# A change to a kernel

A Trainium2 kernel in Tile for eight cores. Each change is traced through the code before it is run; then its result is given, and at the end why.

## The inputs

From the reference program:

~~~python
D_MODEL = 1024
BATCH = 1
SEQ = 512
DEPTH = 2
CHUNK = 64
HEAD_DIM = 64
A_HEADS = 8
A_LEFT_CHUNKS = 8
A_BAND = (A_LEFT_CHUNKS + 1) * CHUNK
REL_CLIP = 128
A_WIDTH = A_HEADS * HEAD_DIM
B_HEADS = 8
B_KV_HEADS = 2
B_WINDOW = 128
B_LEFT_CHUNKS = B_WINDOW // CHUNK - 1
B_BAND = (B_LEFT_CHUNKS + 1) * CHUNK
B_WIDTH = B_HEADS * HEAD_DIM
B_KV_WIDTH = B_KV_HEADS * HEAD_DIM
N_BRANCHES = 2
IN_COLS = 3 * A_WIDTH + B_WIDTH + 2 * B_KV_WIDTH + N_BRANCHES * D_MODEL
D_FF = 2816
N_EXPERTS = 8
TOP_K = 2
D_FF_EXPERT = 1408
N_DENSE = (DEPTH + 1) // 2
N_MOE = DEPTH // 2
EPS = 1e-6
NEG_INF = -1e30
kernel_name = "hybrid_chunk_relpos_swa_sink_moe"
_drawn_inputs = setup_float32
def setup_float32(seed: int = 0) -> dict:
    key = jax.random.key(0)
    ks = jax.random.split(key, 20)
    def nrm(k, shape, scale):
        return jax.random.normal(k, shape, jnp.float32) * scale
    return {
        "x": nrm(ks[0], (BATCH, SEQ, D_MODEL), 1.0),
        "norm_mix": 1.0 + nrm(ks[1], (DEPTH, D_MODEL), 0.05),
        "w_in": nrm(ks[2], (DEPTH, D_MODEL, IN_COLS), D_MODEL ** -0.5),
        "b_gate": nrm(ks[3], (DEPTH, N_BRANCHES * D_MODEL), 0.1),
        "rel_bias": nrm(ks[4], (DEPTH, A_HEADS, 2 * REL_CLIP + 1), 0.1),
        "sinks": nrm(ks[5], (DEPTH, B_HEADS), 0.5),
        "w_branch_a": nrm(ks[6], (DEPTH, A_WIDTH, D_MODEL), A_WIDTH ** -0.5),
        "w_branch_b": nrm(ks[7], (DEPTH, B_WIDTH, D_MODEL), B_WIDTH ** -0.5),
        "w_out": nrm(ks[8], (DEPTH, D_MODEL, D_MODEL), D_MODEL ** -0.5),
        "norm_ffn": 1.0 + nrm(ks[9], (DEPTH, D_MODEL), 0.05),
        "ffn_w_gate": nrm(ks[10], (N_DENSE, D_MODEL, D_FF), D_MODEL ** -0.5),
        "ffn_w_up": nrm(ks[11], (N_DENSE, D_MODEL, D_FF), D_MODEL ** -0.5),
        "ffn_w_down": nrm(ks[12], (N_DENSE, D_FF, D_MODEL), D_FF ** -0.5),
        "w_router": nrm(ks[13], (N_MOE, D_MODEL, N_EXPERTS), D_MODEL ** -0.5),
        "moe_w_gate": nrm(ks[14], (N_MOE, N_EXPERTS, D_MODEL, D_FF_EXPERT), D_MODEL ** -0.5),
        "moe_w_up": nrm(ks[15], (N_MOE, N_EXPERTS, D_MODEL, D_FF_EXPERT), D_MODEL ** -0.5),
        "moe_w_down": nrm(ks[16], (N_MOE, N_EXPERTS, D_FF_EXPERT, D_MODEL), D_FF_EXPERT ** -0.5),
        "norm_final": 1.0 + nrm(ks[17], (D_MODEL,), 0.05),
    }
def setup_float32(seed=0):
    import zlib
    import numpy as np
    out = dict(_drawn_inputs(seed))
    spreads = {}
    factors = {'b_gate': 3.989, 'rel_bias': 2.921, 'sinks': 3.804}
    for name, (base, spread) in spreads.items():
        noise = np.random.default_rng([zlib.crc32(name.encode()), seed]).standard_normal(out[name].shape)
        drawn = base * np.exp(spread * noise) if base else spread * noise
        out[name] = __import__('jax').numpy.asarray(drawn.astype(out[name].dtype))
    for name, factor in factors.items():
        out[name] = (out[name] * factor).astype(out[name].dtype)
    return out
def setup_inputs():
    return {k: jnp.asarray(v).astype(jnp.bfloat16) for k, v in setup_float32(0).items()}
~~~

## The kernel

This version passes the check below.

~~~python
from concourse import mybir, bass
from concourse.masks import make_identity
from concourse.kernels.custom_comms.mesh import tile_mesh_allgather_device, tile_mesh_alltoall_device
BF = mybir.dt.bfloat16
F16 = mybir.dt.float16
F32 = mybir.dt.float32
ACT = mybir.ActivationFunctionType
OP = mybir.AluOpType
AX = mybir.AxisListType
G = [list(range(8))]
W8 = ("core_a", "core_b", "hbm")
C = 160
EPS = 1e-6
NEG = -1e30
def input_shard_spec():
    return {
        "x": (None, W8, None),
        "rel_bias": (None, W8, None),
        "sinks": (None, W8),
        "ffn_w_gate": (None, None, W8),
        "ffn_w_up": (None, None, W8),
        "ffn_w_down": (None, W8, None),
        "moe_w_gate": (None, W8, None, None),
        "moe_w_up": (None, W8, None, None),
        "moe_w_down": (None, W8, None, None),
    }
def kernel(tc, ins, outs):
    nc = tc.nc
    pool, sp = nc.gpsimd, nc.sync
    NOSYNC = mybir.DependencyInfo(mybir.DependencyClass.NoSync, mybir.DependencyReason.DATA)
    SYNC = mybir.DependencyInfo(mybir.DependencyClass.Sync, mybir.DependencyReason.DATA)
    class InOrder:
        def __init__(self, eng):
            self.eng, self.prev = eng, None
        def __getattr__(self, name):
            if name in ("dma_start", "partition_id"):
                return getattr(self.eng, name)
            def call(*a, **k):
                m = getattr(self.eng, name)(*a, **k)
                if not hasattr(m, "ins"):
                    return m
                if self.prev is not None:
                    tc.add_manual_dep(m.ins, self.prev.ins.name, NOSYNC, reason="order")
                self.prev = m
                return m
            return call
    pe, dve, act = InOrder(nc.tensor), InOrder(nc.vector), InOrder(nc.scalar)
    with tc.sbuf_pool(name="wts", bufs=1) as wp, tc.sbuf_pool(name="cst", bufs=1) as cp, \
            tc.sbuf_pool(name="wrk", bufs=1) as sb, tc.psum_pool(name="ps", bufs=8) as pp, \
            tc.tile_pool(name="dr", bufs=1, space=bass.MemoryType.DRAM) as dp:
        def psum(shape=(128, 512), dt=F32):
            return pp.tile(list(shape), dt, name="ps", tag="ps")
        LNEXP = "natural_log_exp_and_others"
        ARS = "abs_reciprocal_sqrt_and_small"
        pid = sp.partition_id()
        xs = cp.tile([64, 1024], BF, name="xs")
        act.dma_start(out=xs[:], in_=ins["x"][0])
        act.preload_act_table_set(ARS)
        gst0 = cp.tile([16, 128], BF, name="gst0")
        gstg = cp.tile([28, 128], BF, name="gstg")
        act.dma_start(out=gst0[:], in_=ins["norm_mix"].rearrange("l (k p) -> (l k) p", p=128))
        act.dma_start(out=gstg[0:16], in_=ins["norm_ffn"].rearrange("l (k p) -> (l k) p", p=128))
        act.dma_start(out=gstg[16:24], in_=ins["norm_final"].rearrange("(k p) -> k p", p=128))
        wqk, wv, wgt, wab, wo = [], [], [], [], []
        hist = []
        anchor = [None]
        depth = [4]
        def ld(out, in_):
            d = sp.dma_start(out=out, in_=in_)
            if len(hist) >= depth[0]:
                tc.add_manual_dep(d.ins, hist[-depth[0]].ins.name, SYNC, reason="pace")
            if hist:
                tc.add_manual_dep(d.ins, hist[-1].ins.name, NOSYNC, reason="order")
            if anchor[0] is not None:
                tc.add_manual_dep(d.ins, anchor[0].ins.name, SYNC, reason="window")
                anchor[0] = None
            hist.append(d)
        def load_qkv(l, part=(0, 6)):
            if part[0] == 0:
                wqk.append(wp.tile([128, 8, 256], BF, name=f"wqk{l}", tag="wqk"))
                wv.append(wp.tile([128, 8, 128], BF, name=f"wv{l}", tag="wv"))
            win = ins["w_in"][l].rearrange("(k p) c -> p k c", p=128)
            for t, c0, src in (
                (wqk[l], 0, pid * 64), (wqk[l], 64, pid * 64 + 1536),
                (wqk[l], 128, pid * 64 + 512), (wqk[l], 192, (pid // 4) * 64 + 2048),
                (wv[l], 0, pid * 64 + 1024), (wv[l], 64, (pid // 4) * 64 + 2176),
            )[part[0]:part[1]]:
                ld(t[:, :, c0:c0 + 64], win[:, :, bass.ds(src, 64)])
        def load_g(l):
            wgt.append(wp.tile([128, 8, 256], BF, name=f"wgt{l}", tag="wgt"))
            win = ins["w_in"][l].rearrange("(k p) c -> p k c", p=128)
            for b in range(2):
                for h in range(2):
                    ld(wgt[l][:, 4 * h:4 * h + 4, b * 128:(b + 1) * 128], win[:, 4 * h:4 * h + 4, bass.ds(pid * 128 + (2304 + b * 1024), 128)])
        def load_ab(l):
            wab.append(wp.tile([128, 8, 1024], BF, name=f"wab{l}", tag="wab"))
            for h in range(4):
                for b, n in ((0, "w_branch_a"), (1, "w_branch_b")):
                    ld(wab[l][64 * b:64 * b + 64, 2 * h:2 * h + 2], ins[n][l].rearrange("(r p) d -> p r d", p=64)[:, 2 * h:2 * h + 2])
        def load_o(l, hs):
            if len(wo) <= l:
                wo.append(wp.tile([128, 8, 1024], BF, name=f"wo{l}", tag="wo"))
            for h in hs:
                ld(wo[l][:, h:h + 1], ins["w_out"][l].rearrange("(k p) d -> p k d", p=128)[:, h:h + 1])
        ffw = wp.tile([128, 11 * 1024], BF, name="ffw", tag="ffmd")
        fg = ffw[:, 0:2816].rearrange("p (k c) -> p k c", k=8)
        fu = ffw[:, 2816:5632].rearrange("p (k c) -> p k c", k=8)
        fd = ffw[:, 5632:8704].rearrange("p (k c) -> p k c", k=3)
        def load_fgu():
            for h in range(2):
                for t, n in ((fg, "ffn_w_gate"), (fu, "ffn_w_up")):
                    ld(t[:, 4 * h:4 * h + 4], ins[n][0].rearrange("(k p) c -> p k c", p=128)[:, 4 * h:4 * h + 4])
        def load_fd():
            ld(fd[:, 0:1], ins["ffn_w_down"][0, 0:128].rearrange("(f p) d -> p f d", p=128))
            ld(fd[:, 1:2], ins["ffn_w_down"][0, 128:256].rearrange("(f p) d -> p f d", p=128))
            ld(fd[0:96, 2], ins["ffn_w_down"][0, 256:352])
        mg = wp.tile([128, 8, 1408], BF, name="mg")
        mu = wp.tile([128, 8, 1408], BF, name="mu")
        def load_gu(ch):
            for n, t in (("moe_w_gate", mg), ("moe_w_up", mu)):
                a, b = ((0, 256), (256, 512), (512, 768), (768, 1024), (1024, 1408))[ch]
                for h in range(2):
                    ld(t[:, 4 * h:4 * h + 4, a:b], ins[n][0, 0].rearrange("(k p) c -> p k c", p=128)[:, 4 * h:4 * h + 4, a:b])
        def load_md():
            md = wp.tile([128, 11, 1024], BF, name="md", tag="ffmd")
            mdv = ins["moe_w_down"][0, 0].rearrange("(k p) c -> p k c", p=128)
            for f in range(0, 11, 2):
                ld(md[:, f:f + 2], mdv[:, f:f + 2]) if f < 10 else ld(md[:, 10:11], mdv[:, 10:11])
            return md
        load_qkv(0, (0, 4))
        idb = cp.tile([128, 128], BF, name="idb")
        make_identity(nc, idb[:])
        rbt = cp.tile([1, 2, 257], BF, name="rbt")
        pool.dma_start(out=rbt[:], in_=ins["rel_bias"].rearrange("l o c -> o l c"))
        snk = cp.tile([128, 2], BF, name="snk")
        pool.dma_start(out=snk[:], in_=ins["sinks"].rearrange("l o -> o l").to_broadcast([128, 2]))
        ones = cp.tile([128, 128], BF, name="ones")
        dve.memset(ones[:], 1.0)
        epst = cp.tile([128, 1], F32, name="epst")
        dve.memset(epst[:], EPS)
        wz = cp.tile([128, 512], BF, name="wz")
        dve.memset(wz[:], 0.0)
        def warm(n, cols=512):
            if n:
                ps = psum()
                for _ in range(n):
                    pe.matmul(ps[:, 0:cols], ones[:], wz[:, 0:cols], start=True, stop=True, skip_group_check=True)
        xT = [sb.tile([128, 4, 64], F32, name=f"xT{c}", bufs=2) for c in range(2)]
        xps = psum((128, 8, 64), BF)
        gps0 = psum((128, 16), BF)
        gn = cp.tile([128, 44], F32, name="gn")
        bh = cp.tile([128, 4], F32, name="bh")
        def rel_tables():
            crow = cp.tile([1, 2, 128], BF, name="crow")
            extt = cp.tile([1, 2, 384], BF, name="extt")
            d_ = dve.tensor_copy(extt[:, :, 0:257], rbt[:])
            for l in range(2):
                d_ = dve.tensor_copy(extt[:, l, 257:384], rbt[:, l, 256:257].to_broadcast([1, 127]))
                d_ = dve.tensor_copy(crow[:, l], rbt[:, l, 256:257].to_broadcast([1, 128]))
            dT = cp.tile([128, 2, 256], BF, name="dT")
            with nc.allow_non_contiguous_dma(reason="toeplitz"):
                e = extt[:]
                for l in range(2):
                    src = bass.AP(tensor=e.tensor, offset=e.offset + 1 + 384 * l, ap=[list(e.ap[0]), [1, 128], [1, 256]])
                    act.dma_start(out=dT[:, l], in_=src)
            return dT, crow
        tabs = []
        def rms(xh, gi, tok=False, w=(0, 0, 0)):
            warm(w[0])
            ps = psum((128, 64))
            xg, sqs = [], []
            for c in range(2):
                sq = sb.tile([128, 4, 64], BF, name="sq", bufs=2)
                act.activation(sq[:], xh[c][:], ACT.Square)
                sqs.append(sq)
            for c in range(2):
                t = sb.tile([128, 4, 64], F32, name="xg", bufs=2)
                dve.tensor_tensor(t[:], xh[c][:], gn[:, gi * 8 + 4 * c:gi * 8 + 4 * c + 4].unsqueeze(2).to_broadcast([128, 4, 64]), OP.mult)
                xg.append(t)
            lps = None
            if tok:
                lps = psum((64, 8))
            for c in range(2):
                for k in range(4):
                    pe.matmul(ps[:], ones[:], sqs[c][:, k], start=(c == 0 and k == 0), stop=(c == 1 and k == 3))
                warm(w[1 + c])
                if tok and c == 0:
                    for k in range(4):
                        pe.matmul(lps[:], xg[0][:, k], wr32[:, k], start=(k == 0), stop=False)
            if tok:
                p1 = psum((64, 1))
                for c in range(2):
                    for k in range(4):
                        pe.matmul(p1[:], sqs[c][:, k], ones[:, 0:1], start=(c == 0 and k == 0), stop=(c == 1 and k == 3))
                for k in range(4, 8):
                    pe.matmul(lps[:], xg[1][:, k - 4], wr32[:, k], start=False, stop=(k == 7))
            rb = sb.tile([128, 64], F32, name="rb")
            if tok:
                ln = sb.tile([128, 64], F32, name="ln")
                act.activation(ln[:], ps[:], ACT.Ln, bias=epst[:], scale=1.0 / 1024)
                act.activation(rb[:], ln[:], ACT.Exp, scale=-0.5)
            else:
                act.activation(rb[:], ps[:], ACT.Abs_reciprocal_sqrt, bias=epst[:], scale=1.0 / 1024)
            hT = [sb.tile([128, 4, 64], F16, name="hT", bufs=2) for c in range(2)]
            for c in range(4):
                dve.tensor_tensor(hT[c // 2][:, 2 * (c % 2):2 * (c % 2) + 2], xg[c // 2][:, 2 * (c % 2):2 * (c % 2) + 2], rb[:].unsqueeze(1).to_broadcast([128, 2, 64]), OP.mult)
            if not tok:
                return hT
            l1 = sb.tile([64, 1], F32, name="l1")
            act.activation(l1[:], p1[:], ACT.Ln, bias=epst[0:64], scale=1.0 / 1024)
            r1 = sb.tile([64, 1], F32, name="r1")
            act.activation(r1[:], l1[:], ACT.Exp, scale=-0.5)
            return hT, lps, r1
        def xchg(pairs, pat=None, a2a=False, sizes=None):
            with tc.collective(replica_groups=G, shared_outs=[p[0] for p in pairs], sems=len(pairs)) as cc:
                for i, p in enumerate(pairs):
                    d, s_ = p[0], p[1]
                    pt, aa, sz = p[2] if len(p) > 2 else (pat, a2a, sizes)
                    kw = {"rearrange" if aa else "repeat": pt}
                    inc = cc.remote_dma_broadcast_einops(d, s_, remote_sem=cc.sems[i], sizes=sz, **kw)
                    cc.wait_inc(cc.sems[i], inc, acquire=[d])
        def gather_h(hT):
            hAt = sb.tile([128, 4, 8, 2, 64], F16, name="hA")
            hA = [hAt[:, c] for c in range(4)]
            xchg([(hA[c].rearrange("p r k t -> p r (k t)"), hT[c // 2][:, 2 * (c % 2):2 * (c % 2) + 2].rearrange("p k t -> p (k t)")) for c in range(4)], "R p f -> S p R f")
            return hA
        def r8(ap):
            return ap.rearrange("p (r t) -> p r t", r=8)
        def table(name):
            act.preload_act_table_set(name)
        ssa = sb.tile([64, 1], F32, name="ssa")
        ssb = sb.tile([64, 1], F32, name="ssb")
        jk = [sb.tile([64, 512], BF, name=f"jk{i}") for i in range(2)]
        act.activation(jk[0][:], xs[:, 0:512], ACT.Square, accum_out=ssa[:])
        dve.scalar_tensor_tensor(jk[1][:], xs[:, 512:1024], 1.0, xs[:, 512:1024], OP.mult, OP.mult, accum_out=ssb[:])
        for k in range(8):
            pe.transpose(xps[:, k], xs[:, k * 128:(k + 1) * 128], idb[0:64, 0:64])
        pe.transpose(gps0[:], gst0[:], idb[0:16, 0:16])
        dve.tensor_scalar(ssb[:], ssb[:], 1.0 / 1024, EPS, OP.mult, OP.add)
        act.copy(gn[:, 0:16], gps0[:])
        rs0 = sb.tile([64, 1], F32, name="rs0")
        act.activation(rs0[:], ssa[:], ACT.Abs_reciprocal_sqrt, bias=ssb[:], scale=1.0 / 1024)
        table("exp_and_others")
        hT = [sb.tile([128, 4, 64], F16, name="hT", bufs=2) for c in range(2)]
        xg0 = [sb.tile([128, 4, 64], F32, name="xg", bufs=2) for c in range(2)]
        dg0 = sb.tile([64, 2, 64], F16, name="dg0")
        rps = psum((128, 64))
        def gained(c):
            dve.tensor_tensor(xg0[c][:], xps[:, 4 * c:4 * c + 4], gn[:, 4 * c:4 * c + 4].unsqueeze(2).to_broadcast([128, 4, 64]), OP.mult)
        gained(0)
        dve.tensor_scalar(dg0[:, 0], idb[0:64, 0:64], rs0[:], None, OP.mult)
        dve.scalar_tensor_tensor(dg0[:, 1], idb[0:64, 0:64], rs0[:], dg0[:, 0], OP.mult, OP.subtract)
        for i in range(2):
            pe.matmul(rps[:], ones[0:64], dg0[:, i], start=(i == 0), stop=(i == 1))
        warm(3)
        for c in range(2):
            if c:
                gained(1)
            for h in range(2):
                dve.tensor_tensor(hT[c][:, 2 * h:2 * h + 2], xg0[c][:, 2 * h:2 * h + 2], rps[:].unsqueeze(1).to_broadcast([128, 2, 64]), OP.mult)
        for c in range(2):
            act.copy(xT[c][:], xps[:, 4 * c:4 * c + 4])
        tabs.extend(rel_tables())
        anchor[0] = dve.prev
        load_qkv(0, (4, 6))
        ld(gstg[24:28], ins["b_gate"].rearrange("l (b r) -> (l b) r", b=2)[:, bass.ds(pid * 128, 128)])
        hA0 = gather_h(hT)
        wr = cp.tile([128, 8, 8], BF, name="wr")
        d_ = act.dma_start(out=wr[:], in_=ins["w_router"][0].rearrange("(k p) e -> p k e", p=128))
        tc.add_manual_dep(d_.ins, dve.prev.ins.name, SYNC, reason="late")
        idh = cp.tile([128, 128], F16, name="idh")
        d_ = dve.tensor_copy(idh[:], idb[:])
        onesr = cp.tile([1, 256], BF, name="onesr")
        dve.memset(onesr[:], 1.0)
        dT, crow = tabs
        iof = cp.tile([128, 128], F32, name="iof")
        pool.iota(iof[:], [[1, 128]], base=-127, channel_multiplier=1, allow_small_or_imprecise_dtypes=True)
        jdb = cp.tile([128, 128], BF, name="jdb")
        dve.tensor_scalar(jdb[:], iof[:], 0.0, None, OP.is_equal)
        it = cp.tile([128, 192], F32, name="it")
        pool.iota(it[:], [[-1, 192]], base=64, channel_multiplier=1, allow_small_or_imprecise_dtypes=True)
        it2 = cp.tile([128, 192], F32, name="it2")
        dve.tensor_scalar(it2[:], it[:], -1.0, None, OP.mult)
        dve.tensor_tensor(it2[:], it2[:], it[:], OP.max)
        sl8 = cp.tile([128, 8], F32, name="sl8")
        for h in range(8):
            dve.memset(sl8[:, h:h + 1], -(2.0 ** -(h + 1)))
        slope = cp.tile([128, 1], F32, name="slope")
        pidv = dve.partition_id()
        dve.tensor_copy(slope[:], sl8[:, bass.ds(pidv, 1)])
        bB = []
        for l in range(2):
            t = cp.tile([128, 193], BF, name=f"bB{l}")
            dve.tensor_scalar(t[:, 0:192], it2[:], slope[:], None, OP.mult)
            dve.memset(t[0:64, 128:192], NEG)
            dve.memset(t[64:128, 0:64], NEG)
            d_ = dve.tensor_copy(t[:, 192:193], snk[:, l:l + 1])
            bB.append(t)
        PB = [cp.tile([128, 257], F16, name=f"PB{i}") for i in range(3)]
        for t in PB:
            dve.memset(t[:, 0:64], 0.0)
        for l in range(2):
            dve.memset(dT[0:64, l, 0:64], NEG)
        itc = cp.tile([128, 256], F16, name="itc")
        pool.iota(itc[:, 0:128], [[1, 128]], base=-1000, channel_multiplier=0, allow_small_or_imprecise_dtypes=True)
        pool.iota(itc[:, 128:256].rearrange("p (g c) -> p g c", g=4), [[0, 4], [1, 32]], base=-872, channel_multiplier=0, allow_small_or_imprecise_dtypes=True)
        iop = cp.tile([128, 128], F32, name="iop")
        pool.iota(iop[:], [[1, 128]], base=0, channel_multiplier=-1, allow_small_or_imprecise_dtypes=True)
        ltri = cp.tile([128, 128], BF, name="ltri")
        ite = cp.tile([64, 8], F32, name="ite")
        pool.iota(ite[:], [[1, 8]], base=0, channel_multiplier=0, allow_small_or_imprecise_dtypes=True)
        def mixer(l, xT, hA):
            SB = {}
            bank = [psum() for _ in range(5)]
            place = {(0, 3): (0, 0), (0, 2): (1, 0), (0, 0): (1, 384), (0, 1): (2, 0),
                     (1, 3): (3, 0), (1, 0): (3, 193), (1, 2): (4, 0), (1, 1): (4, 193)}
            seen = set()
            def bias_mm(bk, c0, n, lhsT, rhs):
                pe.matmul(bank[bk][:, c0:c0 + n], lhsT, rhs, start=bk not in seen, stop=False, skip_group_check=True)
                seen.add(bk)
            order = [(0, 3), (1, 3), (0, 2), (1, 2), (0, 1), (1, 1), (0, 0), (1, 0)]
            def biases():
                for hd, i in order:
                    bk, c0 = place[(hd, i)]
                    if hd == 0:
                        n = 128 * (i + 1)
                        if i >= 2:
                            bias_mm(bk, c0, 128 * (i - 1), crow[:, l], onesr[:, 0:128 * (i - 1)])
                        if i >= 1:
                            bias_mm(bk, c0 + 128 * (i - 1), 128, dT[:, l, 128:256], jdb[:])
                        bias_mm(bk, c0 + 128 * i, 128, dT[:, l, 0:128], jdb[:])
                        SB[(hd, i)] = (bank[bk], c0, n, n, 0)
                    else:
                        n = 128 if i == 0 else 192
                        bias_mm(bk, c0, n + 1, idb[:], bB[l][:, 192 - n:193])
                        SB[(hd, i)] = (bank[bk], c0, n, n + 1, 0 if i == 0 else 128 * i - 64)
            if l == 1:
                biases()
                warm(3)
            else:
                warm(2)
            qps, kps, vps_ = psum(), psum(), psum()
            for c in range(4):
                for ps, w in ((qps, wqk[l][:, :, 0:128]), (kps, wqk[l][:, :, 128:256])):
                    for k in range(2):
                        mm = pe.matmul(r8(ps[:]), w[:, 2 * c + k], hA[c][:, :, k], start=(c == 0 and k == 0), stop=(c == 3 and k == 1))
                        anchor[0] = anchor[0] or mm
            def v_mm(c):
                pe.matmul(r8(vps_[:]), wv[l][:, c, 0:128], hA[c // 2][:, :, c % 2], start=(c == 0), stop=(c == 7))
            if l:
                for c in range(4):
                    v_mm(c)
            else:
                biases()
                gps1 = psum((128, 28), BF)
                pe.transpose(gps1[:], gstg[:], idb[0:28, 0:28])
            if l == 0:
                load_g(0)
                load_ab(0)
                load_o(0, range(0, 5))
            else:
                load_o(1, range(0, 8))
                load_gu(0)
                load_gu(1)
            qT = sb.tile([128, 512], F16, name="qT")
            kT = sb.tile([128, 512], F16, name="kT")
            vT = sb.tile([128, 512], F16, name="vT")
            act.activation(qT[:], qps[:], ACT.Copy, scale=0.125)
            dve.tensor_copy(kT[:], kps[:])
            if l == 0:
                dve.tensor_scalar(ltri[:], iop[:], 0.0, None, OP.is_gt)
                dve.tensor_copy(gn[:, 16:40], gps1[:, 0:24])
                dve.tensor_scalar(bh[:], gps1[:, 24:28], 0.5, None, OP.mult)
            for hd, i in order:
                bk, c0, n, nn, k0 = SB[(hd, i)]
                p0 = 64 * hd
                pe.matmul(bk[:, c0:c0 + n], qT[p0:p0 + 64, 128 * i:128 * i + 128], kT[p0:p0 + 64, k0:k0 + n], start=False, stop=True, skip_group_check=True)
            for c in range(4 * l, 8):
                v_mm(c)
            v = sb.tile([128, 4, 128], F16, name="v")
            vps = psum((128, 4, 128), F16)
            gT = [sb.tile([128, 8, 64], F16, name=f"gT{b}") for b in range(2)]
            gg = [sb.tile([128, 8, 64], F16, name=f"gg{b}") for b in range(2)]
            gps = [None, None]
            def gate_mm(z):
                b, k = z // 8, z % 8
                if k == 0:
                    gps[b] = psum()
                pe.matmul(r8(gps[b][:]), wgt[l][:, k, b * 128:(b + 1) * 128], hA[k // 2][:, :, k % 2], start=(k == 0), stop=(k == 7))
            def gate_act(b):
                act.activation(gT[b][:], r8(gps[b][:]), ACT.Tanh, bias=bh[:, 2 * l + b:2 * l + b + 1], scale=0.5)
            y = sb.tile([128, 8, 64], F16, name="y")
            N = len(order)
            nmx, sm, P, dg, PT, blk = {}, {}, {}, {}, {}, {}
            def R(z):
                if z >= N:
                    return
                bk, c0, n, nn, k0 = SB[order[z]]
                nmx[z] = sb.tile([128, 1], F32, name="nmx", bufs=8)
                dve.tensor_reduce(nmx[z][:], bk[:, c0:c0 + nn], AX.X, OP.max, negate=True)
            def E(z):
                if z >= N:
                    return
                bk, c0, n, nn, k0 = SB[order[z]]
                hd, i = order[z]
                P[z] = sb.tile([128, 512], F16, name="P", bufs=3)[:] if hd == 0 else PB[(z // 2) % 3][:, 64:257] if i else PB[(z // 2) % 3][:, 128:257]
                sm[z] = sb.tile([128, 1], F32, name="sm", bufs=8)
                act.activation(P[z][:, 0:nn], bk[:, c0:c0 + nn], ACT.Exp, bias=nmx[z][:], accum_out=sm[z][:])
            def D(z):
                rs = sb.tile([128, 1], F32, name="rs", bufs=8)
                dve.reciprocal(rs[:], sm[z][:])
                dg[z] = sb.tile([128, 128], F16, name="dg", bufs=4)
                dve.tensor_scalar(dg[z][:], idh[:], rs[:], None, OP.mult)
            def T(z):
                hd, i = order[z]
                pt = psum()
                PT[z] = sb.tile([128, 512], F16, name="PT", bufs=3)
                if hd == 0:
                    src, js = P[z], list(range(i + 1))
                elif i:
                    src, js = PB[(z // 2) % 3], [i - 1, i]
                else:
                    src, js = P[z], [0]
                for c, j in enumerate(js):
                    pe.matmul(pt[:, c * 128:(c + 1) * 128], src[:, c * 128:(c + 1) * 128], dg[z][:], start=True, stop=True, skip_group_check=True)
                n = 128 * len(js)
                if hd == 0:
                    act.copy(PT[z][:, 0:n], pt[:, 0:n])
                else:
                    dve.tensor_copy(PT[z][:, 0:n], pt[:, 0:n])
                blk[z] = js
            def V(z):
                hd, i = order[z]
                p0 = 64 * hd
                for c, j in enumerate(blk[z]):
                    pe.matmul((yq[0][p0:p0 + 64, 128 * i:128 * i + 128] if i else yq[1][p0:p0 + 64]), v[:, j, p0:p0 + 64], PT[z][:, c * 128:(c + 1) * 128],
                              start=(c == 0), stop=(c == len(blk[z]) - 1), skip_group_check=True)
            R(0)
            R(1)
            E(0)
            R(2)
            E(1)
            R(3)
            dve.tensor_copy(vT[:], vps_[:])
            for z in range(3):
                gate_mm(z)
            for t in range(4):
                pe.transpose(vps[:, t], vT[:, t * 128:(t + 1) * 128], idh[:])
            for z in range(3, 5):
                gate_mm(z)
            D(0)
            E(2)
            act.copy(v[:], vps[:])
            R(4)
            D(1)
            E(3)
            yq = [psum()]
            gz = 5
            for z in range(N + 2):
                if z < N:
                    R(z + 5)
                    if z + 2 < N:
                        D(z + 2)
                    if z == 6:
                        yq.append(psum((128, 128)))
                    T(z)
                if z < 4:
                    gate_mm(gz)
                    gate_mm(gz + 1)
                    gz += 2
                E(z + 4)
                if z >= 2:
                    V(z - 2)
                if z == 7:
                    act.copy(y[:, 2:8].rearrange("p s t -> p (s t)"), yq[0][:, 128:512])
                    gate_act(0)
            for z in range(gz, 16):
                gate_mm(z)
            warm(3)
            yc = dve.tensor_copy(y[:, 0:2].rearrange("p s t -> p (s t)"), yq[1][:])
            gate_act(1)
            yl = act.prev
            table(LNEXP if l else ARS)
            yg = sb.tile([128, 8, 64], F16, name="yg")
            xchg([(yg[:], y[:]), (gg[0][:], gT[0][:]), (gg[1][:], gT[1][:])], "R P S F -> S P R F", a2a=True)
            if l == 0:
                anchor[0] = yc
                load_o(0, range(5, 6))
            anchor[0] = yl
            if l == 0:
                load_o(0, range(6, 8))
                load_fgu()
            else:
                load_gu(2)
                load_gu(3)
            GR = ((0, 2), (2, 4), (6, 2))
            pab = {}
            mT = [sb.tile([128, n, 64], F16, name=f"mT{g}") for g, (j0, n) in enumerate(GR)]
            for g, (j0, n) in enumerate(GR):
                psa, psb = psum((128, n, 64)), psum((128, n, 64))
                for j in range(n):
                    for r in range(8):
                        for b, ps in ((0, psa), (1, psb)):
                            pe.matmul(ps[:, j], wab[l][64 * b:64 * b + 64, r, (j0 + j) * 128:(j0 + j + 1) * 128], yg[64 * b:64 * b + 64, r], start=(r == 0), stop=(r == 7))
                t0 = sb.tile([128, n, 64], F32, name="t0", tag=f"t0{g}")
                t1 = sb.tile([128, n, 64], F32, name="t1", tag=f"t1{g}")
                dve.scalar_tensor_tensor(t0[:], gg[0][:, j0:j0 + n], 1.0, psa[:], OP.add, OP.mult)
                dve.scalar_tensor_tensor(t1[:], gg[1][:, j0:j0 + n], 1.0, psb[:], OP.add, OP.mult)
                dve.tensor_tensor(mT[g][:], t0[:], t1[:], OP.add)
            po = [psum((128, 4, 64)) for _ in range(2)]
            for g, (j0, n) in enumerate(GR):
                for jh in range(2):
                    for k in range(n):
                        for j in range(4):
                            pe.matmul(po[jh][:, j], wo[l][:, j0 + k, (4 * jh + j) * 128:(4 * jh + j + 1) * 128], mT[g][:, k],
                                      start=(g == 0 and k == 0 and j == 0), stop=(g == 2 and k == n - 1), skip_group_check=True)
            xn = []
            for c in range(2):
                x_ = sb.tile([128, 4, 64], F32, name=f"xT{c}", bufs=2)
                dve.scalar_tensor_tensor(x_[:], po[c][:], 0.5, xT[c][:], OP.mult, OP.add)
                xn.append(x_)
            return xn
        CH = ((0, 4), (4, 2), (6, 2))
        def scatter_sum(part, xT, group=1):
            snd = [sb.tile([128, 8, n, 64], F16, name=f"snd{c}") for c, (j0, n) in enumerate(CH)]
            rc = [sb.tile([128, 8, n * 64], F16, name=f"rc{c}") for c, (j0, n) in enumerate(CH)]
            for j0 in range(0, 8, group):
                pss = [psum() for _ in range(group)]
                part(j0, pss)
                for j in range(j0, j0 + group):
                    c = 0 if j < 4 else 1 if j < 6 else 2
                    dst, srcp = snd[c][:, :, j - CH[c][0]], pss[j - j0][:].rearrange("p (s t) -> p s t", s=8)
                    if j % 2 == 1:
                        act.copy(dst, srcp)
                    else:
                        dve.tensor_copy(dst, srcp)
            xchg([(rc[c][:], snd[c][:].rearrange("p s j t -> p s (j t)")) for c in range(len(CH))], "R P S F -> S P R F", a2a=True)
            xn = [sb.tile([128, 4, 64], F32, name=f"xT{c}", bufs=2) for c in range(2)]
            for c, (j0, n) in enumerate(CH):
                ps = psum((128, n, 64))
                for r in range(8):
                    pe.matmul(ps[:].rearrange("p k t -> p (k t)"), idh[:], rc[c][:, r], start=(r == 0), stop=(r == 7))
                a = j0 % 4
                dve.tensor_tensor(xn[j0 // 4][:, a:a + n], ps[:], xT[j0 // 4][:, a:a + n], OP.add)
            return xn
        def finish_out(xT):
            fT = rms(xT, 4, w=(0, 2, 2))
            ov = outs[0][0].rearrange("(r t) (h f) -> h t r f", r=8, h=2)
            fo = [sb.tile([64, 512], BF, name=f"fo{c}") for c in range(2)]
            ops = [psum((64, 512)) for c in range(2)]
            for c in range(2):
                for k in range(4):
                    pe.matmul(ops[c][:, k * 128:(k + 1) * 128], fT[c][:, k], idh[:], start=True, stop=True, skip_group_check=True)
            act.copy(fo[0][:], ops[0][:])
            dve.tensor_copy(fo[1][:], ops[1][:])
            og = [wo[1][0:64, 4 * c:4 * c + 4].rearrange("p a (b f) -> p (a b) f", b=2) for c in range(2)]
            xchg([(og[c], fo[c][:]) for c in range(2)], "R p f -> S p R f")
            for h in range(2):
                sp.dma_start(out=ov[h], in_=og[h])
        xT = mixer(0, xT, hA0)
        wr32 = cp.tile([128, 8, 8], F32, name="wr32")
        hT = rms(xT, 2, w=(2, 2, 2))
        table("silu_and_others")
        hA = gather_h(hT)
        warm(7)
        aT = sb.tile([128, 3, 512], F16, name="aT")
        FT = ((0, 128), (1, 128), (2, 96))
        pgu = {(f, b): psum() for f, m in FT for b in range(2)}
        for c in range(4):
            for f, m in FT:
                for b, w in ((0, fg), (1, fu)):
                    for k in range(2):
                        m_ = pe.matmul(r8(pgu[f, b][0:m]), w[:, 2 * c + k, f * 128:f * 128 + m], hA[c][:, :, k], start=(c == 0 and k == 0), stop=(c == 3 and k == 1))
                        anchor[0] = anchor[0] or m_
        load_fd()
        load_qkv(1)
        load_g(1)
        load_ab(1)
        for f, m in FT:
            sg = sb.tile([128, 512], F16, name="sg", bufs=2)
            a_ = act.activation(sg[0:m], pgu[f, 0][0:m], ACT.Silu)
            dve.tensor_tensor(aT[0:m, f], pgu[f, 1][0:m], sg[0:m], OP.mult)
        table(ARS)
        dve.tensor_copy(wr32[:], wr[:])
        def part(j, pss):
            ps = pss[0]
            for f, m in FT:
                pe.matmul(ps[:], fd[0:m, f, j * 128:(j + 1) * 128], aT[0:m, f], start=(f == 0), stop=(f == 2))
        xT = scatter_sum(part, xT)
        hT = rms(xT, 1, w=(0, 2, 2))
        table("exp_and_others")
        hA = gather_h(hT)
        xT = mixer(1, xT, hA)
        hT, lps, r1 = rms(xT, 3, tok=True, w=(0, 0, 0))
        lg = sb.tile([64, 8], F32, name="lg")
        dve.tensor_copy(lg[:], lps[:])
        m8 = sb.tile([64, 8], F32, name="m8")
        i8 = sb.tile([64, 8], mybir.dt.uint32, name="i8")
        dve.max_with_indices(m8[:], i8[:], lg[:])
        df = sb.tile([64, 1], F32, name="df")
        dve.tensor_tensor(df[:], m8[:, 1:2], m8[:, 0:1], OP.subtract)
        i8f = sb.tile([64, 8], F32, name="i8f")
        dve.tensor_copy(i8f[:], i8[:])
        htk = [sb.tile([64, 512], F16, name=f"htk{c}") for c in range(2)]
        hps = [psum((64, 512), F16) for c in range(2)]
        for c in range(2):
            for k in range(4):
                pe.transpose(hps[c][:, k * 128:(k + 1) * 128], hT[c][:, k], idh[:])
        act.copy(htk[0][:], hps[0][:])
        dve.tensor_copy(htk[1][:], hps[1][:])
        ex = sb.tile([64, 1], F32, name="ex")
        act.activation(ex[:], df[:], ACT.Exp, scale=r1[:])
        table("silu_and_others")
        den = sb.tile([64, 1], F32, name="den")
        dve.tensor_scalar(den[:], ex[:], 1.0, None, OP.add)
        w2 = sb.tile([64, 2], F32, name="w2")
        dve.reciprocal(w2[:, 0:1], den[:])
        dve.tensor_tensor(w2[:, 1:2], ex[:], w2[:, 0:1], OP.mult)
        cb1 = sb.tile([64, 8], F32, name="cb1")
        dve.tensor_scalar(cb1[:], ite[:], i8f[:, 0:1], w2[:, 0:1], OP.is_equal, OP.mult)
        cb2 = sb.tile([64, 8], F32, name="cb2")
        dve.tensor_scalar(cb2[:], ite[:], i8f[:, 1:2], w2[:, 1:2], OP.is_equal, OP.mult)
        cb = sb.tile([64, 8], F32, name="cb")
        dve.tensor_tensor(cb[:], cb1[:], cb2[:], OP.add)
        cwa = sb.tile([128, 4, 8], F32, name="cwa")
        hGt = sb.tile([128, 2, 4, 512], F16, name="hG", tag="hA")
        hG = [hGt[:, c] for c in range(2)]
        pg = ("R (a b) f -> S (R b) a f", False, {"b": 16, "a": 4})
        xchg([(hG[0], htk[0][:], pg), (cwa[:], cb[:], ("R (a b) e -> S (R b) a e", False, {"b": 16, "a": 4})), (hG[1], htk[1][:], pg)])
        warm(7)
        cwv_ = sb.tile([128, 4], F32, name="cwv")
        cwv = cwv_[:]
        mk = sb.tile([128, 4], BF, name="mk")
        own = cwa[:, :, bass.ds(pidv, 1)].rearrange("p a o -> p (a o)")
        dve.tensor_scalar(mk[:], own, 0.0, None, OP.is_gt)
        pps = psum((128, 4))
        pe.matmul(pps[:], ltri[:], mk[:], start=True, stop=False, skip_group_check=True)
        for a in range(3):
            pe.matmul(pps[:, a + 1:4], ones[:], mk[:, a:a + 1].to_broadcast([128, 3 - a]), start=False, stop=(a == 2), skip_group_check=True)
        posm = sb.tile([128, 4], F32, name="posm")
        dve.scalar_tensor_tensor(posm[:], mk[:], -1000.0, pps[:], OP.mult, OP.add)
        S = sb.tile([128, 4, 256], F16, name="S")
        for a in range(4):
            dve.tensor_scalar(S[:, a], itc[:], posm[:, a:a + 1], None, OP.is_equal)
        dve.tensor_copy(cwv, own)
        mka = sb.tile([128, 32], BF, name="mka")
        dve.tensor_scalar(mka[:], cwa[:].rearrange("p a e -> p (a e)"), 0.0, None, OP.is_gt)
        hg = sb.tile([128, 8, C], F16, name="hg")
        warm(3)
        first = None
        for k0, kn in ((0, 2), (2, 2), (4, 2), (6, 2)):
            ps = psum((128, 2, C))
            for k in range(k0, k0 + kn):
                for a in range(4):
                    m = pe.matmul(ps[:, k - k0], hG[k // 4][:, a, (k % 4) * 128:(k % 4 + 1) * 128], S[:, a, 0:C], start=(a == 0), stop=(a == 3))
                    first = first or m
            if k0 % 4 == 0:
                dve.tensor_copy(hg[:, k0:k0 + kn], ps[:])
            else:
                act.copy(hg[:, k0:k0 + kn], ps[:])
        cps = psum((128, 32))
        pe.matmul(cps[:], ones[:], mka[:], start=True, stop=True)
        cnt8 = sb.tile([128, 8], F32, name="cnt8")
        dve.tensor_reduce(cnt8[:], cps[:].rearrange("p (a e) -> p e a", a=4), AX.X, OP.add)
        cnt1 = sb.tile([128, 1], F32, name="cnt1")
        dve.tensor_reduce(cnt1[:], cnt8[:], AX.X, OP.max)
        cnt = sb.tile([1, 1], mybir.dt.int32, name="cnt")
        dve.tensor_copy(cnt[:], cnt1[0:1])
        anchor[0] = first
        load_gu(4)
        md = load_md()
        def make_STw():
            dgw = sb.tile([128, 4, 128], F16, name="dgw")
            for a in range(4):
                dve.tensor_scalar(dgw[:, a], idh[:], cwv[:, a:a + 1], None, OP.mult)
            STw = sb.tile([128, 2, 512], F16, name="STw")
            for s in range(2):
                ps = psum()
                for a in range(4):
                    pe.matmul(ps[:, a * 128:(a + 1) * 128], S[:, a, s * 128:s * 128 + 128], dgw[:, a], start=True, stop=True, skip_group_check=True)
                dve.tensor_copy(STw[:, s].rearrange("p (s a b) -> p a s b", a=4, b=16), ps[:].rearrange("p (a s b) -> p a s b", a=4, b=16))
            return STw
        aM = sb.tile([128, 11, C], F16, name="aM")
        for f in range(11):
            ps = psum((128, 2, C))
            for b, w in ((0, mg), (1, mu)):
                for k in range(8):
                    pe.matmul(ps[:, b], w[:, k, f * 128:(f + 1) * 128], hg[:, k], start=(k == 0), stop=(k == 7))
            sg = sb.tile([128, 512], F16, name="sg", bufs=2)
            a_ = act.activation(sg[:, 0:C], ps[:, 0], ACT.Silu)
            dve.tensor_tensor(aM[:, f], ps[:, 1], sg[:, 0:C], OP.mult)
            if f == 1:
                STw = make_STw()
        table(ARS)
        top = nc.values_load(cnt[0:1, 0:1], min_val=0, max_val=512)
        def fresh():
            pe.prev = dve.prev = act.prev = None
        fresh()
        with tc.If(top <= C, preferred_fallthrough_block=True) as br:
            ys2 = sb.tile([128, 512], F16, name="ys2")
            ps4 = [psum() for _ in range(4)]
            for f2 in range(6):
                for h in range(2):
                    for fp in range(2):
                        f = 2 * f2 + fp
                        if f < 11:
                            g = 2 * h + fp
                            pe.matmul(ps4[g][32 * g:32 * g + 32], aM[:, f, 128:160], md[:, f, h * 512:(h + 1) * 512], start=(f < 2), stop=(f >= 9), skip_group_check=True)
            for g in range(4):
                if g % 2:
                    dve.tensor_copy(ys2[32 * g:32 * g + 32], ps4[g][32 * g:32 * g + 32])
                else:
                    act.copy(ys2[32 * g:32 * g + 32], ps4[g][32 * g:32 * g + 32])
            ys = sb.tile([128, 1024], F16, name="ys")
            for h in range(2):
                ps = psum()
                for f in range(11):
                    pe.matmul(ps[:], aM[:, f, 0:128], md[:, f, h * 512:(h + 1) * 512], start=(f == 0), stop=(f == 10))
                if h == 0:
                    dve.tensor_copy(ys[:, 0:512], ps[:])
                else:
                    act.copy(ys[:, 512:1024], ps[:])
            def partm(j0, pss):
                h = j0 // 4
                for j in range(j0, j0 + 4):
                    pe.matmul(pss[j - j0][:], ys2[64 * h:64 * h + 64, (j % 4) * 128:(j % 4 + 1) * 128], STw[64 * h:64 * h + 64, 1], start=True, stop=False)
                for j in range(j0, j0 + 4):
                    pe.matmul(pss[j - j0][:], ys[:, j * 128:(j + 1) * 128], STw[:, 0], start=False, stop=True)
            finish_out(scatter_sum(partm, xT, 4))
        fresh()
        with br.Else():
            hd_ = wab[1][:, 0:4].rearrange("p a b -> p (a b)").bitcast(F16).rearrange("p (k t) -> p k t", k=8)
            for k in range(8):
                ps = psum()
                for a in range(4):
                    pe.matmul(ps[:, a * 128:(a + 1) * 128], hG[k // 4][:, a, (k % 4) * 128:(k % 4 + 1) * 128], idh[:], start=True, stop=True, skip_group_check=True)
                act.copy(hd_[:, k], ps[:])
            aD = wgt[1][:].rearrange("p k c -> p (k c)").bitcast(F16)[:, 0:1408].rearrange("p (f s) -> p f s", f=11)
            yd = [wab[1][:, 4 + a].bitcast(F16) for a in range(4)]
            act.preload_act_table_set("silu_and_others")
            for a in range(4):
                for f in range(11):
                    ps = psum((128, 2, 128))
                    for b, w in ((0, mg), (1, mu)):
                        for k in range(8):
                            pe.matmul(ps[:, b], w[:, k, f * 128:(f + 1) * 128], hd_[:, k, a * 128:(a + 1) * 128], start=(k == 0), stop=(k == 7))
                    sg = sb.tile([128, 512], F16, name="sg", bufs=2)
                    act.activation(sg[:, 0:128], ps[:, 0], ACT.Silu)
                    dve.tensor_tensor(aD[:, f], ps[:, 1], sg[:, 0:128], OP.mult)
                for h in range(2):
                    ps = psum()
                    for f in range(11):
                        pe.matmul(ps[:], aD[:, f], md[:, f, h * 512:(h + 1) * 512], start=(f == 0), stop=(f == 10))
                    dve.tensor_scalar(yd[a][:, h * 512:(h + 1) * 512], ps[:], cwv[:, a:a + 1], None, OP.mult)
            table(ARS)
            def partd(j, pss):
                ps = pss[0]
                for a in range(4):
                    pe.matmul(ps[:].rearrange("p (s a b) -> p a s b", a=4, b=16)[:, a], yd[a][:, j * 128:(j + 1) * 128], idh[:].rearrange("p (s b) -> p s b", b=16), start=True, stop=True, skip_group_check=True)
            finish_out(scatter_sum(partd, xT))
        fresh()
~~~

## The check

Each version is built for the chip and then run in the instruction-level simulator with its race detector on. The run must end, and the outputs must be finite and agree with the reference within bounds. A version can fail by a data race, a semaphore race, a deadlock, NaN or inf, wrong values, a read of memory that it has not written, or a refusal by the build. The simulator fills memory that was never written with NaN and refuses most reads of bytes that still belong to an earlier tile. Tile gives a tile its slot at its first write; tiles of one tag take their slots in the order in which the code first writes them, while other ready work may be reordered; a deadlock over slots is found when the kernel is built.

## Change 1, to the kernel above

~~~diff
--- before.py
+++ after.py
@@ -102,6 +102,8 @@
                 wo.append(wp.tile([128, 8, 1024], BF, name=f"wo{l}", tag="wo"))
             for h in hs:
                 ld(wo[l][:, h:h + 1], ins["w_out"][l].rearrange("(k p) d -> p k d", p=128)[:, h:h + 1])
+        def load_oh(l, h, i):
+            ld(wo[l][:, h, 512 * i:512 * i + 512], ins["w_out"][l].rearrange("(k p) d -> p k d", p=128)[:, h, 512 * i:512 * i + 512])
         ffw = wp.tile([128, 11 * 1024], BF, name="ffw", tag="ffmd")
         fg = ffw[:, 0:2816].rearrange("p (k c) -> p k c", k=8)
         fu = ffw[:, 2816:5632].rearrange("p (k c) -> p k c", k=8)
@@ -266,8 +268,6 @@
         ld(gstg[24:28], ins["b_gate"].rearrange("l (b r) -> (l b) r", b=2)[:, bass.ds(pid * 128, 128)])
         hA0 = gather_h(hT)
         wr = cp.tile([128, 8, 8], BF, name="wr")
-        d_ = act.dma_start(out=wr[:], in_=ins["w_router"][0].rearrange("(k p) e -> p k e", p=128))
-        tc.add_manual_dep(d_.ins, dve.prev.ins.name, SYNC, reason="late")
         idh = cp.tile([128, 128], F16, name="idh")
         d_ = dve.tensor_copy(idh[:], idb[:])
         onesr = cp.tile([1, 256], BF, name="onesr")
@@ -358,6 +358,7 @@
                 load_g(0)
                 load_ab(0)
                 load_o(0, range(0, 5))
+                load_oh(0, 5, 0)
             else:
                 load_o(1, range(0, 8))
                 load_gu(0)
@@ -485,7 +486,7 @@
             xchg([(yg[:], y[:]), (gg[0][:], gT[0][:]), (gg[1][:], gT[1][:])], "R P S F -> S P R F", a2a=True)
             if l == 0:
                 anchor[0] = yc
-                load_o(0, range(5, 6))
+                load_oh(0, 5, 1)
             anchor[0] = yl
             if l == 0:
                 load_o(0, range(6, 8))
@@ -493,27 +494,32 @@
             else:
                 load_gu(2)
                 load_gu(3)
-            GR = ((0, 2), (2, 4), (6, 2))
-            pab = {}
-            mT = [sb.tile([128, n, 64], F16, name=f"mT{g}") for g, (j0, n) in enumerate(GR)]
+            GR = ((0, 2), (2, 2), (4, 2), (6, 2))
+            mT = [sb.tile([128, 2, 64], F16, name=f"mT{g}") for g in range(4)]
+            tt = [[sb.tile([128, 2, 64], F32, name=f"t{b}{g}") for b in range(2)] for g in range(4)]
+            pab = [psum((128, 2, 2, 64)) for g in range(4)]
             for g, (j0, n) in enumerate(GR):
-                psa, psb = psum((128, n, 64)), psum((128, n, 64))
                 for j in range(n):
                     for r in range(8):
-                        for b, ps in ((0, psa), (1, psb)):
-                            pe.matmul(ps[:, j], wab[l][64 * b:64 * b + 64, r, (j0 + j) * 128:(j0 + j + 1) * 128], yg[64 * b:64 * b + 64, r], start=(r == 0), stop=(r == 7))
-                t0 = sb.tile([128, n, 64], F32, name="t0", tag=f"t0{g}")
-                t1 = sb.tile([128, n, 64], F32, name="t1", tag=f"t1{g}")
-                dve.scalar_tensor_tensor(t0[:], gg[0][:, j0:j0 + n], 1.0, psa[:], OP.add, OP.mult)
-                dve.scalar_tensor_tensor(t1[:], gg[1][:, j0:j0 + n], 1.0, psb[:], OP.add, OP.mult)
-                dve.tensor_tensor(mT[g][:], t0[:], t1[:], OP.add)
+                        for b in range(2):
+                            pe.matmul(pab[g][:, b, j], wab[l][64 * b:64 * b + 64, r, (j0 + j) * 128:(j0 + j + 1) * 128], yg[64 * b:64 * b + 64, r],
+                                      start=(j == 0 and r == 0 and b == 0), stop=(r == 7), skip_group_check=True)
+            def gated(g, b):
+                j0, n = GR[g]
+                dve.scalar_tensor_tensor(tt[g][b][:], gg[b][:, j0:j0 + n], 1.0, pab[g][:, b], OP.add, OP.mult)
+            gated(0, 0)
+            for g in range(4):
+                gated(g, 1)
+                if g < 3:
+                    gated(g + 1, 0)
+                dve.tensor_tensor(mT[g][:], tt[g][0][:], tt[g][1][:], OP.add)
             po = [psum((128, 4, 64)) for _ in range(2)]
             for g, (j0, n) in enumerate(GR):
                 for jh in range(2):
                     for k in range(n):
                         for j in range(4):
                             pe.matmul(po[jh][:, j], wo[l][:, j0 + k, (4 * jh + j) * 128:(4 * jh + j + 1) * 128], mT[g][:, k],
-                                      start=(g == 0 and k == 0 and j == 0), stop=(g == 2 and k == n - 1), skip_group_check=True)
+                                      start=(g == 0 and k == 0 and j == 0), stop=(g == 3 and k == n - 1), skip_group_check=True)
             xn = []
             for c in range(2):
                 x_ = sb.tile([128, 4, 64], F32, name=f"xT{c}", bufs=2)
@@ -574,6 +580,7 @@
                         anchor[0] = anchor[0] or m_
         load_fd()
         load_qkv(1)
+        ld(wr[:], ins["w_router"][0].rearrange("(k p) e -> p k e", p=128))
         load_g(1)
         load_ab(1)
         for f, m in FT:
@@ -581,7 +588,6 @@
             a_ = act.activation(sg[0:m], pgu[f, 0][0:m], ACT.Silu)
             dve.tensor_tensor(aT[0:m, f], pgu[f, 1][0:m], sg[0:m], OP.mult)
         table(ARS)
-        dve.tensor_copy(wr32[:], wr[:])
         def part(j, pss):
             ps = pss[0]
             for f, m in FT:
@@ -590,6 +596,7 @@
         hT = rms(xT, 1, w=(0, 2, 2))
         table("exp_and_others")
         hA = gather_h(hT)
+        dve.tensor_copy(wr32[:], wr[:])
         xT = mixer(1, xT, hA)
         hT, lps, r1 = rms(xT, 3, tok=True, w=(0, 0, 0))
         lg = sb.tile([64, 8], F32, name="lg")
~~~

### Trace

1. The diff, hunk by hunk.
 - `load_oh` is new: one DMA of 512 columns of one k-slice into `wo[l]`.
 - The early `act.dma_start` into `wr`, with its "late" dependency, is removed. The `wr` tile stays.
 - In `mixer(0)`, `load_oh(0, 5, 0)` follows `load_o(0, range(0, 5))`.
 - After the exchange, `load_oh(0, 5, 1)` replaces `load_o(0, range(5, 6))`.
 - `GR` becomes four pairs. `psa` and `psb` become one PSUM tile `pab[g]` of shape (128, 2, 2, 64). The temporaries become `tt[g][b]`, and `start` is set once per `pab[g]`. A `gated` helper reorders the vector work.
 - The `stop` of `po` moves to `g == 3`.
 - `ld(wr[:], ...)` is added between `load_qkv(1)` and `load_g(1)`.
 - The `wr32` copy moves from before `part` to after the second `gather_h`.

2. Are all bytes of `wo[0]` still written? Slices 0 to 4 come from `load_o(0, range(0, 5))`. Slice 5 gets columns 0:512 from `i=0` and 512:1024 from `i=1`. Slices 6 and 7 come from `load_o(0, range(6, 8))`. Both sides of the new DMA are [128, 512] BF. `wo[0]` exists by then, because `load_o(0, range(0, 5))` appended it. The halves are disjoint, and the first is loaded before any reader. This closes.

3. Can the pacing of `ld` form a cycle? Each DMA waits on the fourth one before it and keeps order with the last. `load_oh(0, 5, 0)` takes no anchor, since `load_g(0)` has already consumed the one set by the q/k matmul. `load_oh(0, 5, 1)` takes `yc`, as the DMA it replaces did. Its destination needs no slot released by later work. No cycle arises here.

4. Who writes `wr` before `dve.tensor_copy(wr32[:], wr[:])`? The only writer is now `ld(wr[:], ...)`, traced before the copy. The source view is [128, 8, 8], matching the tile. `wr32` is first read in `rms(xT, 3, tok=True, ...)`, after `mixer(1)`, and the copy precedes that call. The new DMA stands behind `load_qkv(1)`, whose slots are freed by layer-0 projections, so the vector engine waits on nothing that waits on the copy. With the early DMA its "late" dependency also goes, and nothing else named that DMA. This closes.

5. Space. Old temporaries: 2 × (512 + 1024 + 512) = 4096 bytes per partition. New: 8 × 512 = 4096. Old `mT`: 256 + 512 + 256 = 1024. New: 4 × 256 = 1024. The names `t00` to `t13` are distinct, so no two live temporaries share a slot. No growth.

6. PSUM slots. `pab[g]` takes 2 × 2 × 64 × 4 = 1024 bytes and so one bank. Four `pab` tiles and two `po` tiles make six of the eight slots. First writes run `pab[0]` to `pab[3]`, then `po[0]` and `po[1]`, the trace order. Earlier holders (`gps`, `yq`, `warm`) are freed by reads already traced. The `gated` calls follow all `pab` matmuls and need nothing from `po`. No deadlock is visible.

7. Is the single `start` right for four accumulation groups in one bank? For `g=0` the issue order is j=0, r=0, b=0 (start), then j=0, r=0, b=1, then r=1 b=0, and so on to r=7 b=1; then j=1, ending at j=1, r=7, b=1. The four groups occupy disjoint columns: `[b=0,j=0]` 0:64, `[0,1]` 64:128, `[1,0]` 128:192, `[1,1]` 192:256. The Trainium skill's page on PSUM allows `first_mm` only on the first matmul issued in a bank, with disjoint columns: later groups find clear bits and overwrite. In strictly sequential terms the sums are right.

8. Are those matmuls sequential in the array, though? The operands are `wab[l][64 * b:64 * b + 64, r, ...]` and `yg[64 * b:64 * b + 64, r]`. For b=0 they start at partition 0 and for b=1 at partition 64, each with K=64. These are two different row tiles, rows 0–63 and 64–127. Each output covers all 128 partitions, so all four quadrants, with 64 fp32 columns.

9. Which banks do the two row tiles write? Before, b=0 wrote `psa` and b=1 wrote `psb`, two tiles and so two banks. Now both write `pab[g][:, b, j]`, one bank, alternating with every instruction. The Trainium skill's "PSUM — Partial Sum Buffer" says two TensorE writes from different row tiles of one tiling mode into one bank and quadrant raise a collision, with error at four or more fp32 columns per matmul. Here there are 64 columns.

10. Does anything order the pair? Both go through `pe`, whose dependency is `NOSYNC`: issue order only. The skill's "TensorE: Matmul & The Clock Gate" describes matmuls on different row groups running concurrently, with starts about 4 ns apart, though starting and completing in program order. Completion order does not keep their writes apart in time. The b=1 matmul can also write while the b=0 matmul carrying `start` is still clearing bits and writing. No semaphore or other instruction stands between them. The suspicion does not close.

11. Do other matmuls of this shape share a bank? The score matmuls use `qT[p0:p0 + 64, ...]` for both heads, but `place` puts head 0 in banks 0–2 and head 1 in banks 3–4. `partm` uses `ys2[64 * h:64 * h + 64, ...]`, and each `pss` tile sees a single h. Those 64-row tiles stay in separate banks; the merged `pab[g]` is the place where they meet.

12. Vector reads. `gated` takes `gg[b]` from SBUF and `pab[g][:, b]` from PSUM, one PSUM tensor input, both [128, 2, 64]. Each `pab[g]` read waits for that bank's matmuls, because Tile guards pairs of different engines by bank. The add reads `tt[g][0]` and `tt[g][1]` after both writes. `po` opens on g=0, k=0, j=0 in each jh and closes at g=3, k=1; its matmuls have K=128, so no row tiles arise there. This closes.

13. Weighing. Loads, slots, space and sums hold. The fault left is the first b=0/b=1 pair into `pab[0]` in `mixer(0)`: two row tiles writing one PSUM bank and its quadrants with only queue order between them. It recurs for every g, j and r in both layers. The forecast is a PSUM bank conflict, reported as a data race before any output is compared. What remains uncertain is whether the simulator models overlap of row tiles within TensorE; if it does not, the values come out right.

Verdict before the run: it fails with a data race (chance of passing: 27 in 100).

### Result

The version failed with a data race.

~~~text
concourse.bass_interp.WorkerRaceCondition: Worker process crashed during simulation: 1 (exit code 1), 2 (exit code 1), 3 (exit code 1), 4 (exit code 1), 5 (exit code 1), 6 (exit code 1), 7 (exit code 1), 8 (exit code 1)
Worker 1 raised bass_rust.PsumBankConflict: PSUM bank conflict (core 0): PE WRITE(ps_551) and the earlier PE WRITE(ps_551) both use PSUM bank 1, partitions 0-31, and nothing orders them: the earlier instruction is PE instruction #240 and engine PE is only synchronized with PE instructions through #226. PSUM collision: two Tensor Engine matmuls from different row tiles (stationary operands at SBUF partitions 0 and 64, tiling mode 64x128) write the same PSUM bank quadrant (partitions 0-127 and 0-127) without ordering. The PE array runs different row tiles of one tiling mode concurrently; on trn2 [cut]
Prior Instruction I-555 :  PE Matmult wait:S[DMAHOSTGEN2_88]>=32 out=[dt.float32@ps_551_set:[[256, 128], [1, 64]]] in=[dt.float16@yg_523_set:[[512, 64], [1, 64]], dt.bfloat16@wab0_315_set:[[8192, 64], [1, 128]]] start_tensor_calc=True stop_tensor_calc=False tile_size=(64, 128) tile_position=(0, 0) ldweights=False  layer=timed_kernel
Current Instruction I-556 :  PE Matmult out=[dt.float32@ps_551_set+128:[[256, 128], [1, 64]]] in=[dt.float16@yg_523_set+32768:[[512, 64], [1, 64]], dt.bfloat16@wab0_315_set+524288:[[8192, 64], [1, 128]]] start_tensor_calc=False stop_tensor_calc=False tile_size=(64, 128) tile_position=(64, 0) ldweights=False  layer=timed_kernel
Prior Instruction Traceback:
File "kernel.py", line 566, in kernel
xT = mixer(0, xT, hA0)
File "kernel.py", line 505, in mixer
pe.matmul(pab[g][:, b, j], wab[l][64 * b:64 * b + 64, r, (j0 + j) * 128:(j0 + j + 1) * 128], yg[64 * b:64 * b + 64, r],
File "kernel.py", line 39, in call
m = getattr(self.eng, name)(*a,
~~~

## Trying a fix

Step 9 found it: I-555 (b=0, tile position (0, 0)) and I-556 (b=1, (64, 0), output +128) both write `ps_551`, bank 1. Every repetition needs mending, so each `(g, b)` gets its own bank, as `psa` and `psb` had; step 11 found no other such pair.

~~~diff
--- before.py
+++ after.py
@@ -498,14 +498,14 @@
             mT = [sb.tile([128, 2, 64], F16, name=f"mT{g}") for g in range(4)]
             tt = [[sb.tile([128, 2, 64], F32, name=f"t{b}{g}") for b in range(2)] for g in range(4)]
-            pab = [psum((128, 2, 2, 64)) for g in range(4)]
+            pab = [[psum((128, 2, 64)) for b in range(2)] for g in range(4)]
             for g, (j0, n) in enumerate(GR):
                 for j in range(n):
                     for r in range(8):
                         for b in range(2):
-                            pe.matmul(pab[g][:, b, j], wab[l][64 * b:64 * b + 64, r, (j0 + j) * 128:(j0 + j + 1) * 128], yg[64 * b:64 * b + 64, r],
-                                      start=(j == 0 and r == 0 and b == 0), stop=(r == 7), skip_group_check=True)
+                            pe.matmul(pab[g][b][:, j], wab[l][64 * b:64 * b + 64, r, (j0 + j) * 128:(j0 + j + 1) * 128], yg[64 * b:64 * b + 64, r],
+                                      start=(r == 0), stop=(r == 7), skip_group_check=True)
             def gated(g, b):
                 j0, n = GR[g]
-                dve.scalar_tensor_tensor(tt[g][b][:], gg[b][:, j0:j0 + n], 1.0, pab[g][:, b], OP.add, OP.mult)
+                dve.scalar_tensor_tensor(tt[g][b][:], gg[b][:, j0:j0 + n], 1.0, pab[g][b][:], OP.add, OP.mult)
             gated(0, 0)
             for g in range(4):
~~~

The two row tiles now write different banks. Each bank holds two groups one after the other, so `start` at r=0 clears bits only of finished columns. The risk is the count: eight `pab` tiles fill all eight slots, and `po` needs two more. Those slots come free with `gated(0, 0)` and `gated(0, 1)`, which need nothing from `po` and precede `mT[0]`, so no cycle arises. The later moved loads remain unexercised, a small risk. Chance of passing: 88 in 100.

The patched version passed the check.

The run confirms that separate banks end the conflict, that ten tiles fit eight slots without deadlock, and that the values agree; it was not run on a chip, and no run tested the moved loads or the `start` change alone. The patch cures the fault: the two branches' matmuls may still overlap, now into different banks. It gives up the shared bank per pair of columns, but keeps the four pairs and the reordered `gated` calls.

## Why change 1 failed

The deciding rule is in the message and in the Trainium skill's PSUM page: matmuls from different row tiles of one tiling mode must not write one bank and quadrant unordered. Queue order does not count as order for such a pair, and Tile adds no wait between matmuls of two row tiles that write one tile. Before the change the separate `psa` and `psb` protected these lines. A chip would be harmed: that page measured error 1004 at four or more fp32 columns.

The trace in hindsight. The forecast was right. Steps 8 to 10 decided it, and step 13 named the very pair. The result answers step 13's doubt as far as the check goes: the race detector reports two row tiles of one tiling mode that write one bank quadrant with nothing ordering them. The patched version's pass bears out step 13 on loads and space. It does not test the single `start` of step 7, since the patch gives each group its own `start` again.

Step 11 holds: `V` also writes `yq[0]` with both heads, but its operands `v[:, j, p0:p0 + 64]` span all 128 partitions, so they are column tiles, not row tiles. Two details elsewhere are false. Step 1 puts the `wr32` copy after the second `gather_h`, but counting `hA0 = gather_h(hT)` it follows the third call. Step 6 says the tile of `warm` is freed by reads, but nothing reads that tile; it is freed once its own matmuls are done. Neither touches the verdict.

To carry over. When PSUM tiles are merged, compare the start partitions of the operands of all matmuls that then share a bank: contractions of at most 64 rows in one tiling mode that start in different row tiles, such as partitions 0 and 64, must not write one quadrant of a bank unless something other than queue order separates them. Disjoint columns and program order are not enough; separate banks are.
